# A change to a kernel

A Trainium2 kernel in Tile. Each change is traced through the code before it is run; then its result is given, and at the end why.

## The inputs

From the reference program:

~~~python
D_MODEL = 2048
BATCH = 1
SEQ = 512
DEPTH = 1
DEC_BATCH = 8
DEC_SEQ = 8
PAST_LEN = 1024
PAGE_SIZE = 128
N_RET_HEADS = 8
RET_DK = 128
RET_DV = 128
RET_CHUNK = 128
ROPE_BASE = 10000.0
N_DIFF_HEADS = 8
DIFF_D = 64
DIFF_DV = 2 * DIFF_D
Q_BLOCK = 128
N_BUCKETS = 32
MAX_EXACT = N_BUCKETS // 2
MAX_DISTANCE = 128
N_MEM = 256
N_XHEADS = 4
X_HEAD_DIM = 128
D_FF = -(-8 * D_MODEL // (3 * 256)) * 256
RMS_EPS = 1e-6
RET_W = N_RET_HEADS * RET_DV
DIFF_W = N_DIFF_HEADS * DIFF_DV
MIX_WIDTH = RET_W + DIFF_W
IN_COLS = (N_RET_HEADS * RET_DK, N_RET_HEADS * RET_DK, RET_W, RET_W,
           N_DIFF_HEADS * 2 * DIFF_D, N_DIFF_HEADS * 2 * DIFF_D, DIFF_W)
D_IN = sum(IN_COLS)
IN_SPLITS = tuple(int(v) for v in np.cumsum(IN_COLS)[:-1])
kernel_name = 'hymba_retention_diffattn_decoder_step'
~~~

The reference program's inputs, by name, type and shape:

~~~text
x_prompt: float32 [1, 512, 2048]
x_sample: float32 [8, 8, 2048]
cache_k: float32 [1, 80, 128, 8, 128]
cache_v: float32 [1, 80, 128, 8, 128]
state_ret: float32 [1, 8, 8, 128, 128]
cache_mem_k: float32 [1, 8, 256, 4, 128]
cache_mem_v: float32 [1, 8, 256, 4, 128]
page_table: int32 [8, 8]
mem_prompt: float32 [1, 256, 2048]
rel_bias: float32 [32, 8]
norm_pre_mix: float32 [1, 2048]
norm_post_mix: float32 [1, 2048]
norm_pre_x: float32 [1, 2048]
norm_post_x: float32 [1, 2048]
norm_pre_ffn: float32 [1, 2048]
norm_post_ffn: float32 [1, 2048]
norm_mem: float32 [1, 2048]
w_in: float32 [1, 2048, 7168]
w_out: float32 [1, 2048, 2048]
ret_gn: float32 [1, 1024]
diff_gn: float32 [1, 1024]
lam_q1: float32 [1, 64]
lam_k1: float32 [1, 64]
lam_q2: float32 [1, 64]
lam_k2: float32 [1, 64]
w_xq: float32 [1, 2048, 512]
w_xk: float32 [1, 2048, 512]
w_xv: float32 [1, 2048, 512]
w_xo: float32 [1, 512, 2048]
w_gate: float32 [1, 2048, 5632]
w_up: float32 [1, 2048, 5632]
w_down: float32 [1, 5632, 2048]
~~~

## The kernel

This version passes the check below. Parts that the changes do not touch are left out, as marked.

~~~python
import math
from contextlib import ExitStack
from types import SimpleNamespace
import numpy as np
import concourse.bacc as bacc
import concourse.bass as bass
import concourse.tile as tile
from concourse import mybir
from concourse._compat import with_exitstack
from concourse.bass_utils import run_bass_kernel_spmd
from concourse.masks import make_identity
F32 = mybir.dt.float32
# ... lines 13 to 20 left out
P = 128
D = 2048
KT = D // P
TP, NB, TS = 512, 8, 8
NS = NB * TS
T = TP + NS
HN = T // 2
# ... lines 28 to 30 left out
NMEM = 256
# ... lines 32 to 39 left out
GPM, GQM, GPX, GQX, GPF, GQF, GMEM, GRET, GDIF = 0, 16, 32, 48, 64, 80, 96, 112, 120
@with_exitstack
def step_kernel(ctx: ExitStack, tc: tile.TileContext, a: dict, o: dict):
    nc = tc.nc
    V, S, G, TE, SY = nc.vector, nc.scalar, nc.gpsimd, nc.tensor, nc.sync
    def act(out, in_, func, **kw):
        S.activation(out, in_, func, **kw)
    cp = ctx.enter_context(tc.tile_pool(name="cp", bufs=1))
    wp = ctx.enter_context(tc.tile_pool(name="wp", bufs=2))
    tg = ctx.enter_context(tc.tile_pool(name="tg", bufs=5))
    ap_ = ctx.enter_context(tc.tile_pool(name="acts", bufs=1))
    dp = ctx.enter_context(tc.tile_pool(name="dp", bufs=1, space=DRAM))
    ident = cp.tile([P, P], F32, name="ident")
    make_identity(nc, ident)
    ones = cp.tile([P, P], F32, name="ones")
    G.memset(ones, 1.0)
    epst = cp.tile([P, 1], F32, name="epst")
# ... lines 57 to 62 stand in the diff
    x2d = dp.tile([KT, P, T], F32, name="x2d")
    fd = dp.tile([FT - 8 * NFC, P, T], F32, name="fd")
    fo = dp.tile([NFC, 4, 7, P, T], F32, name="fo")
    def bank(name):
        return pa.tile([P, 512], F32, tag="a", name=name)
    def t576(name):
        return tg.tile([P, T], F32, tag="t576", name=name)
# ... lines 70 to 75 left out
    def wsplit(raw, name, n=1024):
        hi = wp.tile([P, 1024], F32R, tag="whi", name=f"wh_{name}")[:, :n]
        act(hi, raw, AF.Copy)
# ... lines 79 to 82 left out
    def wload(src, name, n=1024):
        return wsplit(wraw(src, name, n), name, n)
    def split(hi, lo, src, gain=None):
        if gain is None:
            act(hi, src, AF.Copy)
            V.tensor_tensor(lo, src, hi.bitcast(F32), ALU.subtract)
        else:
            act(hi, src, AF.Copy, scale=gain)
            V.scalar_tensor_tensor(lo, src, gain, hi.bitcast(F32), ALU.mult, ALU.subtract)
    def xhalves(hi, lo):
        return (hi[:, :HN], lo[:, :HN]), (hi[:, HN:], lo[:, HN:])
    def mm3(outs, w, x, start, stop):
        whi, wlo = w
        for i, (ws, xi) in enumerate(((whi, 0), (whi, 1), (wlo, 0))):
            for po, h in outs:
                TE.matmul(po, ws, x[h][xi], start=start and i == 0, stop=stop and i == 2)
    def dpair(name):
        t = pd.tile([P, 2, 512], F32, tag="d", name=name)
        outs = [(t[:, 0, :HN], 0), (t[:, 1, :HN], 1)]
        return outs, [(t[:, :, :HN], halves)]
    def apair(name, bk=None):
        t0, t1 = (bk or bank)(name + "a"), (bk or bank)(name + "b")
        outs = [(t0[:, :HN], 0), (t1[:, :HN], 1)]
        return outs, [(t0[:, :HN], lambda t: t[:, :HN]), (t1[:, :HN], lambda t: t[:, HN:T])]
    def gemm_block(src, xs, evac, name, order=None):
# ... lines 108 to 110 left out
        ws = None
        for i in range(nk):
            if i % 8 == 0:
                ws = wload(src[order[i] // 8], f"{name}_{i}")
            k = order[i]
            mm3(outs, (ws[0][:, k % 8, :], ws[1][:, k % 8, :]), xs[k], i == 0, i == nk - 1)
        evac(parts)
    def gemm_group(src, xs, evacs, name, order, prep, prs=None, pre=None, raw=None):
# ... lines 119 to 121 left out
        for c in range(KT // 2):
            ws = wload(src[c], f"{name}_{c}", nb * 2 * P)
# ... lines 124 to 126 left out
            for i in (2 * c, 2 * c + 1):
                k = order[i]
                for j in range(nb):
                    wi = 2 * j + i - 2 * c
                    mm3(prs[j][0], (ws[0][:, wi, :], ws[1][:, wi, :]), xs[k], i == 0, i == KT - 1)
# ... lines 132 to 138 left out
    def raw_evac(dst, parts, eng=0):
        for i, (ps, vw) in enumerate(parts):
            if i % 2 < eng:
                V.tensor_copy(vw(dst), ps)
            else:
                act(vw(dst), ps, AF.Copy)
    def bcast_rstd(accs, out, n, width, tag, bk=None, dve=True):
        accs = accs if isinstance(accs, list) else [accs]
        bk = bk or bank
        cw = next(c for c in (128, 96, 64) if width % c == 0)
        nch = width // cw
        pr = bk(f"{tag}_pr")
        for i in range(nch):
            for j, acc in enumerate(accs):
                TE.matmul(
                    pr[:cw, i : i + 1],
                    acc[:, i * cw : (i + 1) * cw],
                    ones[:, 0:1],
                    start=j == 0,
                    stop=j == len(accs) - 1,
                )
        r = cp.tile([P, 8], F32, tag="rsm", name=f"{tag}_r", bufs=2)
        act(r[:cw, :nch], pr[:cw, :nch], AF.Sqrt, scale=1.0 / n, bias=epst[:cw])
        V.reciprocal(r[:cw, :nch], r[:cw, :nch])
        if dve:
            V.tensor_tensor(
                out[:cw].rearrange("p (c j) -> p c j", j=cw),
                ident[:cw, :cw].unsqueeze(1).to_broadcast([cw, nch, cw]),
                r[:cw, :nch].unsqueeze(2).to_broadcast([cw, nch, cw]),
                ALU.mult,
            )
        else:
            for i in range(nch):
                act(out[:cw, i * cw : (i + 1) * cw], ident[:cw, :cw], AF.Copy, scale=r[:cw, i : i + 1])
        nh = (width + 511) // 512
        w = width // nh
        pbs = [bk(f"{tag}_ps{i}") for i in range(nh)]
        for i in range(nh):
            TE.matmul(pbs[i][:, :w], ones[:cw], out[:cw, i * w : (i + 1) * w], start=True, stop=True)
        for i in range(nh):
            o_ = out[:, i * w : (i + 1) * w]
            if i == nh - 1 and dve:
                V.tensor_copy(o_, pbs[i][:, :w])
            else:
                act(o_, pbs[i][:, :w], AF.Copy)
    SL = [f"ac{i}" for i in range(32)] + [f"sx{i}" for i in range(24)]
    spool = {}
    def slot(i, name, dtype=F32):
        pool = ap_ if i < 32 else spool["s2"]
        return pool.tile([P, T], dtype, tag=SL[i], name=name)
# ... lines 189 to 194 left out
    def opslot(op, st):
        return op * 8 + st
    O11, O2H, O2L, OAH, OAL, OBH, OBL = range(7)
# ... lines 198 to 201 left out
    def strassen_env(fp, fbank):
# ... lines 203 to 206 left out
        def w2(name):
            return fp.tile([P, 1024], F32, tag="wraw2", name=name, bufs=3)
# ... lines 209 to 215 left out
        def put_x(k, y, gain, b12=None):
# ... lines 217 to 226 left out
                p1 = hl(b12 or fp.tile([P, T], F32R, tag="b12", name=f"b12_{st}", bufs=2))
# ... lines 228 to 231 left out
        def build_t(st):
            b11, b12 = xgs[st][:, :HN], xgs[st][:, HN:]
            b21, b22 = xgs[st + 8][:, :HN], xgs[st + 8][:, HN:]
            ta = fp.tile([P, T], F32, tag="tt", name=f"ta{st}", bufs=2)
            tb = fp.tile([P, T], F32, tag="tt", name=f"tb{st}", bufs=2)
# ... lines 237 to 253 left out
        def strassen(b0, b1, nm, tfirst=False):
# ... lines 255 to 260 left out
            def prod(bk, w, op, first):
                for st in range(8):
                    for i, (wx, xi) in enumerate(((0, 0), (0, 1), (1, 0))):
                        TE.matmul(
# ... lines 265 to 269 left out
                            skip_group_check=True,
                        )
            def ctmp(name):
                return fp.tile([P, HN], F32, tag="ctmp", name=f"{name}{nm}", bufs=4)
# ... lines 274 to 289 left out
            def p2():
                prod(X, wsplit3(a12, f"p2{nm}"), O21, False)
                act(t0[:, :HN], X[:, :HN], AF.Copy)
# ... lines 293 to 306 left out
        return SimpleNamespace(ops=ops, hx=hx, w2=w2, put_x=put_x, build_t=build_t, strassen=strassen)
    with ExitStack() as pha:
# ... lines 309 to 314 left out
        kvd = dp.tile([NS, 8, 2 * P], F32, name="kvd")
        ph1 = pha.enter_context(ExitStack())
        spool["s2"] = ph1.enter_context(tc.tile_pool(name="s2a", bufs=1))
        fa = ph1.enter_context(tc.tile_pool(name="fa", bufs=1))
# ... lines 319 to 321 left out
        e1 = strassen_env(fa, fb1)
        acc = fa.tile([P, T], F32, name="acc0")
        def prep_x(k):
            xk = t576(f"x{k}")
            SY.dma_start(xk, a["xT"][k])
            e1.put_x(k, xk, gains[:, GPM + k : GPM + k + 1])
            if k == 0:
                act(acc, xk, AF.Square)
            else:
                act(xk, xk, AF.Square)
                V.tensor_tensor(acc, acc, xk, ALU.add)
        inr = [t576(f"inr{j}") for j in range(4)]
        gemm_group(
            a["w_in_g"],
            e1.hx,
# ... lines 337 to 343 left out
        for i in range(3):
            S.dma_start(rawd[i], inr[i])
        for st in range(8):
            e1.build_t(st)
# ... lines 348 to 352 left out
        TE.matmul(lps[:, :2], ones[:64], lamp, start=True, stop=True)
# ... lines 354 to 360 left out
        V.tensor_scalar(dgn, gains[:, GDIF : GDIF + 8], 1.0 - LAM_INIT, None, ALU.mult)
        pti = e1.w2("pti")[:, :64].bitcast(I32)
        SY.dma_start(pti, a["page_table"].to_broadcast([P, NB * NPG]))
        ptf = e1.w2("ptf")[:, :64]
# ... lines 365 to 368 left out
        V.tensor_copy(iof, io)
        idx = cA.tile([P, NB * NPG], U32, name="idx")
        V.tensor_scalar(idx, ptf, float(P), iof, ALU.mult, ALU.add)
        rb33 = cA.tile([33, 8], F32, name="rb33")
        SY.dma_start(rb33[:32], a["rel_bias"])
        G.memset(rb33[32:33, :], NEG)
        ohp = e1.w2("ohp")[:33, :BW]
# ... lines 376 to 381 stand in the diff
            TE.matmul(p0[:8], rb33, ohp[:, :512], start=True, stop=True)
            TE.matmul(p1[:8, : BW - 512], rb33, ohp[:, 512:], start=True, stop=True)
            act(row[:, :512], p0[:8], AF.Copy)
            act(row[:, 512:], p1[:8, : BW - 512], AF.Copy)
            SY.dma_start(br8d, row)
            for h in range(8):
                SY.dma_start(biasd[h], br8d[h : h + 1, :].to_broadcast([P, BW]))
        newm = cA.tile([P, 8], F32, name="newm")
        SY.dma_start(newm, a["newm"])
        selp = e1.w2("selp")[:, :128]
# ... lines 392 to 396 left out
        def gate_out(h, t):
            V.tensor_tensor(t, t, rstd, ALU.mult)
            act(t, t, AF.Silu)
            S.dma_start(gd[h], t)
        def fin_in(b, t):
            h = b % 8
            if b >= 48 or 40 <= b < 48:
                V.tensor_tensor(t, t, rstd, ALU.mult)
                S.dma_start(o["vT" if b >= 48 else "kT"][h], t)
            elif b >= 32:
                V.scalar_tensor_tensor(t, t, 0.125, rstd, ALU.mult, ALU.mult)
                S.dma_start(qd[h], t)
            elif b >= 24:
                gate_out(h, t)
            else:
                S.dma_start(rawd[RAW[b]], t)
        units = [(32 + h, 40 + h) for h in range(8)] + [(48 + 2 * i, 49 + 2 * i) for i in range(4)]
        units += [(25, 26), (27, 28), (4, 5), (6, 7)]
        for n, (b0, b1) in enumerate(units):
            steps = e1.strassen(a["w_in"][b0], a["w_in"][b1], f"in{n}")
            next(steps)
            if n == 0:
                bcast_rstd(acc, rstd, D, T, "rs0", fb1, dve=False)
                gate_out(0, inr[3])
# ... lines 421 to 426 stand in the diff
        pda = pha.enter_context(tc.tile_pool(name="pda", bufs=3, space=PSUM))
        paa = pha.enter_context(tc.tile_pool(name="paa", bufs=3, space=PSUM))
        pua = pha.enter_context(tc.tile_pool(name="pua", bufs=1, space=PSUM))
        pra = pha.enter_context(tc.tile_pool(name="pra", bufs=1, space=PSUM))
        def bank_a(name):
            return paa.tile([P, 512], F32, tag="a", name=name)
        def rbank(name):
            return pra.tile([P, 512], F32, tag="r", name=name)
        def half_block(src, xs, evac, name, order=NAT):
            ps = [None, None]
            NSP = 2
            for c in range(2):
# ... lines 439 to 442 left out
                for q in range(NSP):
                    n = 8 // NSP
                    sl = slice(q * n * P, (q + 1) * n * P)
                    split(hi[:, sl], lo[:, sl], raw[:, sl])
# ... lines 447 to 454 left out
        tA = pha.enter_context(tc.tile_pool(name="tA", bufs=2))
# ... lines 456 to 463 left out
        def kvt(name, w=1024):
            return tA.tile([P, 1024], F32, tag="kv", name=name, bufs=5)[:, :w]
        for st in range(8):
            t = t576(f"xh{st}")
            SY.dma_start(t[:, :HN], a["xT"][st][:, HN:])
            p1 = hl(slot(opslot(OAH, st), f"xh{st}", F32R))
            split(p1[0], p1[1], t[:, :HN], gains[:, GPM + st : GPM + st + 1])
            acts[st] = (e1.ops[O11][st], p1)
            acts[st + 8] = e1.hx[st + 8]
        qts = tA.tile([P, 8, NS], F32, name="qts", bufs=1)
        kts = tA.tile([P, 8, NS], F32, name="kts", bufs=1)
        vts = tA.tile([NS, 8, P], F32, name="vts", bufs=1)
        msb = tA.tile([P, 8, NS], F32, name="msb", bufs=1)
# ... lines 477 to 482 left out
        def prep_samples():
# ... lines 484 to 486 left out
            for g in range(2):
                pvs = sbank(f"vns{g}")
                for hh in range(4):
                    h = 4 * g + hh
                    SY.dma_start(msb[:, h, :], o["vT"][h][:, TP:])
                    TE.transpose(pvs[:NS, hh * P : (hh + 1) * P], msb[:, h, :], ident)
                V.tensor_copy(vts[:, 4 * g : 4 * g + 4, :].rearrange("p h v -> p (h v)"), pvs[:NS])
# ... lines 494 to 498 left out
        def prep_sample_bias():
# ... lines 500 to 507 left out
            for i in range(2):
# ... lines 509 to 511 left out
                V.tensor_tensor(
                    lt,
                    rb4.unsqueeze(2).to_broadcast([P, 8, 16]),
                    msel[:, i : i + 1, :].to_broadcast([P, 8, 16]),
# ... lines 516 to 534 left out
        def to_cols(on, nm, bk=None):
# ... lines 536 to 545 left out
        def diff_prompt(h):
# ... lines 547 to 562 left out
            pv = bank_a(f"vn{h}")
            for i in range(4):
                TE.transpose(pv[:, i * P : (i + 1) * P], v[:, i * P : (i + 1) * P], ident)
            vn = t512(f"vn{h}")
# ... lines 567 to 616 left out
        def sample_unit(b):
# ... lines 618 to 629 left out
            for c in range(2):
                ps = sbank(f"s{nm}_{c}")
                for c2 in range(4):
                    kc = kv_load(a["ck"], b * NPG + 4 * c + c2, f"k{nm}_{c}_{c2}")
                    for e in range(2):
                        for hp in range(4):
                            h = 2 * hp + e
                            TE.matmul(
# ... lines 638 to 642 left out
                                skip_group_check=True,
# ... lines 644 to 657 left out
            for e in range(2):
                for hp in range(4):
                    h = 2 * hp + e
                    TE.matmul(
# ... lines 662 to 666 left out
                        skip_group_check=True,
# ... lines 668 to 693 left out
            def ov(i, w, vals):
                for hp in range(4):
                    c0 = i * 64 + hp * 16
                    TE.matmul(
# ... lines 698 to 702 left out
                        skip_group_check=True,
# ... lines 704 to 769 left out
        def ret_head(h, q, k, v):
# ... lines 771 to 774 left out
            pk, pv = rbank(f"rkn{h}"), rbank(f"rvn{h}")
# ... lines 776 to 778 left out
            kn, vn = r512(f"rkn{h}"), r512(f"rvn{h}")
# ... lines 780 to 785 left out
            kvs = tA.tile([NS, 2 * P], F32, tag="kvs", name=f"kvs{h}", bufs=1)
# ... lines 787 to 848 left out
            for g in range(2):
                pg = pos[:, g * P : (g + 1) * P]
                s0 = tA.tile([P, 4, P], F32, tag="s0", name=f"s0_{h}_{g}", bufs=1)
                SY.dma_start(s0, a["state"][h][:, 4 * g : 4 * g + 4, :])
                TE.matmul(
# ... lines 854 to 858 left out
                    skip_group_check=True,
                )
                for j in range(4):
                    c0 = TP + 8 * (4 * g + j) - 24
                    TE.matmul(
# ... lines 864 to 868 left out
                        skip_group_check=True,
# ... lines 870 to 886 left out
            act(
# ... lines 888 to 890 left out
                scale=gcol,
            )
            return om
        def ret_gate(h, om):
# ... lines 895 to 906 left out
            S.dma_start(mixd[h], gt)
        prep_ret()
        for h in range(8):
# ... lines 910 to 918 left out
            elif h < 7:
                S.dma_start(omd[h - NGA], om)
        for h in range(NGA, 8):
            ret_gate(h, om)
    spool["s2"] = ctx.enter_context(tc.tile_pool(name="s2", bufs=1))
    y1 = ctx.enter_context(ExitStack())
    y1p = y1.enter_context(tc.tile_pool(name="y1", bufs=1))
    acc1 = y1p.tile([P, T], F32, name="acc1")
    rsb = y1p.tile([P, T], F32, name="rsb")
    ph2 = ExitStack()
    fb = ph2.enter_context(tc.tile_pool(name="fb", bufs=1))
    pf2 = ph2.enter_context(tc.tile_pool(name="pf2", bufs=8, space=PSUM))
    def fb2(name):
        return pf2.tile([P, 512], F32, tag="f", name=name)
    e3 = strassen_env(fb, fb2)
    def prep_mix(k):
        early = k % 8 == 0
        xg = t576(f"mxg{k}") if early else slot(opslot(OBH if k < 8 else OBL, k % 8), f"mxg{k}")
# ... lines 937 to 939 left out
    KO = list(range(KT - KEEP, KT)) + list(range(KT - KEEP))
    kept = {}
    def post_out(j, t):
        sq = acc1 if j == 0 else t576(f"osq{j}")
        act(sq, t, AF.Square)
        act(t, t, AF.Copy, scale=gains[:, GQM + j : GQM + j + 1])
        if j < KT - KEEP:
            S.dma_start(yd[j], t)
        else:
            kept[j] = t
        if j > 0:
            (V if j >= KT - 2 else G).tensor_tensor(acc1, acc1, sq, ALU.add)
    og = [t576(f"og{j}") for j in range(4)]
    gemm_group(
# ... lines 954 to 959 left out
        prs=[apair(f"wo{j}", fb2) for j in range(4)],
        raw=og,
    )
    for st in range(8):
# ... lines 964 to 966 left out
    for n in range(2, 8):
        steps = e3.strassen(a["w_out"][2 * n], a["w_out"][2 * n + 1], f"wo{n}", n == 7)
        next(steps)
        for i, t in enumerate(next(steps)):
            post_out(2 * n + i, t)
    xks = []
    for k in KO[:2]:
        t = t576("xk")
        SY.dma_start(t, a["xT"][k])
        xks.append(t)
    XS = [opslot(OAL, st) for st in range(8)] + [opslot(OBH, st) for st in range(8)]
    xr = []
    for k in range(KT):
        if k < KT - KEEP:
            t = slot(XS[k], f"xr{k}")
            SY.dma_start(t, yd[k])
# ... lines 983 to 989 stand in the diff
    pa = pctx.enter_context(tc.tile_pool(name="pa", bufs=3, space=PSUM))
    pu_ = pctx.enter_context(tc.tile_pool(name="pu", bufs=1, space=PSUM))
    m0 = ctx.enter_context(ExitStack())
    m0p = m0.enter_context(tc.tile_pool(name="m0", bufs=1))
    acc2 = m0p.tile([P, T], F32, name="acc2")
    def post_evac(dst, acc, g0):
        def mk(j):
            def f(parts):
                y = dst(j)
                sq = acc if j == 0 else t576(f"psq{g0}_{j}")
                for ps, vw in parts:
                    act(vw(sq), ps, AF.Square)
                for ps, vw in parts:
                    act(vw(y), ps, AF.Copy, scale=gains[:, g0 + j : g0 + j + 1])
                if j > 0:
# ... lines 1005 to 1045 stand in the diff
            SY.dma_start(t, src)
            V.tensor_tensor(y, y, t, ALU.add)
        else:
            G.dma_start(y, src, accum_op=ALU.add)
    def prep_b1(k):
        ym = xr[k]
        y = t576(f"ym{k}")
        V.tensor_tensor(y, ym, rsb, ALU.mult)
# ... lines 1054 to 1058 left out
        split(hi, lo, y, gains[:, GPX + k : GPX + k + 1])
        S.dma_start(x1d[k], y)
        if k == KO[0]:
            act(acc2, y, AF.Square)
        else:
            act(ym, y, AF.Square)
            V.tensor_tensor(acc2, acc2, ym, ALU.add)
    rsx = m0p.tile([P, T], F32, name="rsx")
    xqs = m0p.tile([P, XH, NS + 24], F32, name="xqs")
    G.memset(xqs[:, :, NS:], 0.0)
    xq = [None] * XH
    u0 = pu_.tile([P, 512], F32, tag="u", name="xq_u")
    a0 = bank("xq_3a")
    xprs = [dpair("xq_0"), dpair("xq_1"), apair("xq_2")]
    xprs.append(
# ... lines 1074 to 1080 left out
    def ev_xq_raw(h):
        def f(_):
            V.tensor_tensor(xq[h], xq[h], rsx, ALU.mult)
            V.tensor_copy(xqs[:, h, :NS], xq[h][:, TP:])
        return f
    gemm_group(
        a["w_xq_g"],
        acts,
        [ev_xq_raw(h) for h in range(XH)],
        "xq",
        KO,
        prep_b1,
        prs=xprs,
# ... lines 1094 to 1101 stand in the diff
    def cl(name):
        i = cll[cti[0] % len(cll)]
        cti[0] += 1
        return slot(i, name)[:, :512]
    def ct(name):
        i = ctl[cti[1] % len(ctl)]
        cti[1] += 1
        return slot(i, name)[:, :512]
    oact, oxs = [], []
    for h in range(XH):
        hi = slot(opslot(h, 4), f"oh{h}", F32R)
        lo = slot(opslot(h, 5), f"ol{h}", F32R)
        oact.append((hi, lo))
        oxs.append(xhalves(hi, lo))
    xos = m0p.tile([P, XH, NS], F32, name="xos")
    SC = 128.0**-0.5
    def small2(name, w):
        return m0p.tile([P, 8], F32, tag="sm2", name=name, bufs=8)[:, :w]
    def softmax_rows(ps, pr, n, nm):
        nmx, sm = small2(f"m{nm}", n), small2(f"z{nm}", n)
        V.tensor_reduce(nmx, ps, AX.X, ALU.max, negate=True)
        V.tensor_scalar(nmx, nmx, SC, None, ALU.mult)
        for j in range(n):
            act(pr[j], ps[:, j, :], AF.Exp, scale=SC, bias=nmx[:, j : j + 1], accum_out=sm[:, j : j + 1])
        V.reciprocal(sm, sm)
        return sm
    def cross_sample(b0):
        nm = f"s{b0}"
        kcs, vcs = [], []
        for j in range(2):
            kk, vv = [], []
            for i in range(2):
                t = cl(f"xkc{b0 + j}_{i}")
                SY.dma_start(t, a["cmk"][b0 + j, i])
                kk.append(t)
            for i in range(2):
                t = cl(f"xvc{b0 + j}_{i}")
                SY.dma_start(t, a["cmv"][b0 + j, i])
                vv.append(t)
            kcs.append(kk)
            vcs.append(vv)
        ps = pu_.tile([P, 512], F32, tag="u", name=f"xss{b0}")
        for j in range(2):
            for hh in range(XH):
                TE.matmul(
                    ps[32 * hh : 32 * hh + 32, j * NMEM : (j + 1) * NMEM],
                    xqs[:, hh, 8 * (b0 + j) : 8 * (b0 + j) + 32],
                    kcs[j][hh // 2][:, (hh % 2) * NMEM : (hh % 2 + 1) * NMEM],
# ... lines 1150 to 1154 left out
        sm = softmax_rows(psv, [pr[:, j * NMEM : (j + 1) * NMEM] for j in range(2)], 2, nm)
        prv = pr.rearrange("p (j k) -> p j k", j=2)
        V.tensor_tensor(prv, prv, sm.unsqueeze(2).to_broadcast([P, 2, NMEM]), ALU.mult)
        pt = bank(f"yt{b0}")
        for i in range(4):
            TE.transpose(pt[:, i * P : (i + 1) * P], pr[:, i * P : (i + 1) * P], ident)
        ptb = ct(f"ypt{b0}")
        act(ptb, pt, AF.Copy)
        po = bank(f"yo{b0}")
# ... lines 1164 to 1173 left out
                    )
        ob = ct(f"yob{b0}")[:, : 2 * P]
        V.tensor_copy(ob, po[:, : 2 * P])
        pt2 = bank(f"yt2{b0}")
        for j in range(2):
            TE.transpose(pt2[:, j * P : (j + 1) * P], ob[:, j * P : (j + 1) * P], ident)
        V.tensor_copy(
# ... lines 1181 to 1208 stand in the diff
            TE.matmul(
                ps[:, qb // 2, (qb % 2) * NMEM : (qb % 2 + 1) * NMEM],
                xq[h][:, qb * P : (qb + 1) * P],
                mkT[h],
                start=True,
                stop=True,
            )
        psv = ps.rearrange("p a (b k) -> p (a b) k", b=2)
        prs = [ct(f"xp{h}_{i}") for i in range(2)]
        sm = softmax_rows(psv, [prs[j // 2][:, (j % 2) * NMEM : (j % 2 + 1) * NMEM] for j in range(4)], 4, f"p{h}")
        pt = [bank(f"xt{h}_{k}") for k in range(2)]
        for i in range(2):
            prv = prs[i].rearrange("p (j k) -> p j k", j=2)
            V.tensor_tensor(
                prv, prv, sm[:, 2 * i : 2 * i + 2].unsqueeze(2).to_broadcast([P, 2, NMEM]), ALU.mult
            )
            for j in range(2):
                for k in range(2):
                    qb = 2 * i + j
                    TE.transpose(
                        pt[k][:, qb * P : (qb + 1) * P], prs[i][:, j * NMEM + k * P : j * NMEM + (k + 1) * P], ident
                    )
        pts = [ct(f"xpt{h}_{k}") for k in range(2)]
        act(pts[0], pt[0], AF.Copy)
        V.tensor_copy(pts[1], pt[1])
        po = bank(f"xo{h}")
        for k in range(2):
            TE.matmul(po, mvn[h][:, k * P : (k + 1) * P], pts[k], start=k == 0, stop=k == 1)
# ... lines 1237 to 1264 stand in the diff
        split(oact[h][0][:, TP:], oact[h][1][:, TP:], xos[:, h, :])
    m0.close()
    y1.close()
    fp = ctx.enter_context(tc.tile_pool(name="fp", bufs=1))
    acc3 = fp.tile([P, T], F32, name="acc3")
    acc4 = fp.tile([P, T], F32, name="acc4")
    rsf = fp.tile([P, T], F32, name="rsf")
    def w2(name):
        return fp.tile([P, 1024], F32, tag="wraw2", name=name, bufs=3)
    yslot = {}
    free = [opslot(op, 7) for op in range(7)] + [opslot(op, 6) for op in range(7)]
    for st in range(6, -1, -1):
        for k in (st, st + 8):
            yslot[k] = free.pop(0)
    yx = [None] * KT
# ... lines 1280 to 1285 stand in the diff
        if j % 2 == 0:
            ws = wload(a["w_xo"][j // 2], f"xo{j}")
        for k in range(XH):
# ... lines 1289 to 1299 stand in the diff
        y = t576(f"ym2_{k}")
        V.tensor_tensor(y, ym, rsf, ALU.mult)
        add_dram(y, x1d[k], k in (0, 8))
        e2.put_x(k, y, gains[:, GPF + k : GPF + k + 1])
        S.dma_start(x2d[k], y)
        if k == 0:
            act(acc4, y, AF.Square)
        else:
            act(ym, y, AF.Square)
            V.tensor_tensor(acc4, acc4, ym, ALU.add)
    def store_ops(p, f0, f1):
        c, st = divmod(p, 4)
        if c == NFC:
            S.dma_start(fd[2 * st], f0)
            S.dma_start(fd[2 * st + 1], f1)
            return
        def stage(name):
            return fp.tile([P, T], F32R, tag="b12", name=f"{name}_{p}", bufs=2)
        b11, b12, b21, b22 = f0[:, :HN], f0[:, HN:], f1[:, :HN], f1[:, HN:]
        ta = fp.tile([P, T], F32, tag="tt", name=f"fta{p}", bufs=2)
        tb = fp.tile([P, T], F32, tag="tt", name=f"ftb{p}", bufs=2)
        V.tensor_tensor(ta[:, :HN], b12, b11, ALU.subtract)
        V.tensor_tensor(ta[:, HN:], b22, ta[:, :HN], ALU.subtract)
        V.tensor_tensor(tb[:, :HN], b22, b12, ALU.subtract)
        V.tensor_tensor(tb[:, HN:], b21, ta[:, HN:], ALU.subtract)
        t = stage("s11")
        split(t[:, :HN], t[:, HN:], b11)
        S.dma_start(fo[c, st, 0], t.bitcast(F32))
        for e, src in ((1, f1), (3, ta), (5, tb)):
            hi, lo = stage(f"sh{e}"), stage(f"sl{e}")
            split(hi, lo, src)
            for i, x in enumerate((hi, lo)):
                S.dma_start(
# ... lines 1333 to 1335 left out
    g4 = [apair(f"gu{j}", fbank) for j in range(4)]
    gut = [t576(f"gu{j}") for j in range(4)]
    def ev_gate(i):
        def f(_):
            V.tensor_tensor(gut[2 * i], gut[2 * i], rsf, ALU.mult)
            act(gut[2 * i], gut[2 * i], AF.Silu)
        return f
    def ev_up(i):
        def f(_):
            u = gut[2 * i + 1]
            V.tensor_tensor(u, u, rsf, ALU.mult)
# ... lines 1347 to 1358 left out
    for st in range(8):
        e2.build_t(st)
    for p in range(1, FT // 2):
# ... lines 1362 to 1364 left out
        if p == 1:
            bcast_rstd(acc4, rsf, D, T, "rsf", fbank, dve=False)
# ... lines 1367 to 1370 left out
        for t in gs:
            V.tensor_tensor(t, t, rsf, ALU.mult)
# ... lines 1373 to 1376 left out
        for i in range(2):
            V.tensor_tensor(us[i], us[i], rsf, ALU.mult)
            V.tensor_tensor(us[i], us[i], gs[i], ALU.mult)
        store_ops(p, us[0], us[1])
    ORD = [O11, OAH, OAL, OBH, OBL, O2H, O2L]
    sfree = [opslot(op, st) for op in ORD for st in range(8)]
# ... lines 1383 to 1413 left out
        pool, tag, bufs = wtags[turn[0] % 6]
# ... lines 1415 to 1423 left out
    def down_unit(c, p, ops, sl=None):
# ... lines 1425 to 1438 left out
        def wx(raw, i):
# ... lines 1440 to 1448 left out
        def prod(bk, w, e, start):
            for st in range(4):
                for i, (wi, xi) in enumerate(((0, 0), (0, 1), (1, 0))):
                    TE.matmul(
# ... lines 1453 to 1457 left out
                        skip_group_check=True,
# ... lines 1459 to 1500 left out
    held = iter(ea[8:24])
    def w2r(name):
        return fp.tile([P, 1024], F32R, tag="wraw2", name=name, bufs=3)
# ... lines 1504 to 1546 left out
    for h in range(2):
        hs = cols[h]
        n = hs.stop - hs.start
        for j in range(KT):
# ... lines 1551 to 1554 left out
            pb = fbank(f"dl{h}_{j}")
# ... lines 1556 to 1567 left out
def _consts():
# ... lines 1569 to 1594 left out
    c["bdm"] = (np.arange(64)[:, None] % 32 // 8 == np.arange(4)[None, :]).astype(f4)
# ... lines 1596 to 1609 left out
    c["oh_s"] = ohs.reshape(2, 128, 136)
    ms = np.zeros((4, 32, 2, 16), f4)
    for t in range(8):
        for m in range(2):
            ms[t % 4, :, t // 4, m * 8 + t] = 1.0
    c["msel"] = ms.reshape(128, 2, 16)
# ... lines 1616 to 1626 left out
def _wblocks(w, rows=8):
    k, n = w.shape
    return np.ascontiguousarray(
        w.reshape(k // (rows * P), rows, P, n // P, P).transpose(3, 0, 2, 1, 4)
    )
def _wgroup(ws, order):
    w = np.stack([v.reshape(KT, P, P)[order] for v in ws])
    nb = len(ws)
    return np.ascontiguousarray(
        w.reshape(nb, KT // 2, 2, P, P).transpose(1, 3, 0, 2, 4).reshape(KT // 2, P, nb * 2, P)
    )
def kernel(**inp):
    n = {k: np.asarray(v) for k, v in inp.items()}
    perm = np.concatenate([np.arange(0, 128, 2), np.arange(1, 128, 2)])
    A = {}
    x = np.concatenate([n["x_prompt"][0], n["x_sample"].reshape(NS, D)], 0)
    A["xT"] = np.ascontiguousarray(x.T.reshape(KT, P, T))
    A["memT"] = np.ascontiguousarray(n["mem_prompt"][0].T.reshape(KT, P, NMEM))
    cols = []
    for nm in ("norm_pre_mix", "norm_post_mix", "norm_pre_x", "norm_post_x", "norm_pre_ffn", "norm_post_ffn", "norm_mem"):
        cols.append(n[nm][0].reshape(KT, P).T)
    cols.append(n["ret_gn"][0].reshape(8, P).T)
    cols.append(n["diff_gn"][0].reshape(8, P).T)
    A["gains"] = np.ascontiguousarray(np.concatenate(cols, 1))
    A["lam"] = np.ascontiguousarray(np.stack([n[k][0] for k in ("lam_q1", "lam_q2", "lam_k1", "lam_k2")], 1))
    A["page_table"] = np.ascontiguousarray(n["page_table"].reshape(1, NB * NPG))
    A["rel_bias"] = n["rel_bias"]
    A["rel_bias4"] = np.tile(n["rel_bias"], (4, 1))
    w = n["w_in"][0]
    pc = np.arange(w.shape[1])
    pc[:2048] = (np.arange(16)[:, None] * 128 + perm[None, :]).reshape(-1)
    w = w[:, pc]
    A["w_in"] = _wblocks(w)
    nat = list(range(KT))
    so = [k for s in range(8) for k in (s, s + 8)]
    A["w_in_g"] = _wgroup([w[:, j * P : (j + 1) * P] for j in (0, 8, 16, 24)], so)
    wo = n["w_out"][0]
    A["w_out_g"] = _wgroup([wo[:, j * P : (j + 1) * P] for j in range(4)], so)
    wq = n["w_xq"][0]
    A["w_xq_g"] = _wgroup([wq[:, j * P : (j + 1) * P] for j in range(4)], nat[14:] + nat[:14])
    wg, wu = n["w_gate"][0], n["w_up"][0]
# ... lines 1668 to 1675 stand in the diff
        n["w_xo"][0].reshape(4, P, 8, 2, P).transpose(2, 1, 3, 0, 4).reshape(8, P, 8, P)
    )
    wd = n["w_down"][0].reshape(FT, P, KT, P)
    A["w_down"] = np.ascontiguousarray(
        wd[: 8 * NFC].reshape(NFC, 4, 2, P, KT, P).transpose(0, 4, 3, 2, 1, 5).reshape(NFC, KT, P, 8, P)
    )
    A["w_down_l"] = np.ascontiguousarray(
        wd[8 * NFC :].reshape(4, P, 8, 2, P).transpose(2, 1, 3, 0, 4).reshape(8, P, 1024)
    )
    A["ck"] = np.ascontiguousarray(n["cache_k"][0].transpose(0, 3, 2, 1)).reshape(NPHYS * P, 1024)
    A["cv"] = np.ascontiguousarray(n["cache_v"][0]).reshape(NPHYS * P, 1024)
    A["state"] = np.ascontiguousarray(n["state_ret"][0][:, :, perm, :].transpose(1, 2, 0, 3))
    A["cmk"] = np.ascontiguousarray(
        n["cache_mem_k"][0].reshape(NB, NMEM, 2, 2, P).transpose(0, 2, 4, 3, 1).reshape(NB, 2, P, 512)
    )
    A["cmv"] = np.ascontiguousarray(n["cache_mem_v"][0].reshape(NB, 2, P, XH * P))
    A.update(_consts())
    outs = {
        "yT": (KT, P, T),
# ... lines 1695 to 1697 left out
        "rets": (8, P, NB, P),
        "memT": (8, P, NMEM),
    }
    nc = bacc.Bacc("TRN2", target_bir_lowering=False, num_devices=1)
    aps = {k: nc.dram_tensor(k, v.shape, mybir.dt.from_np(v.dtype), kind="ExternalInput").ap() for k, v in A.items()}
# ... lines 1703 to 1705 left out
    res = run_bass_kernel_spmd(nc, [A], core_ids=[0]).results[0]
    R = {k: np.asarray(res["o_" + k]) for k in outs}
    y = R["yT"].reshape(D, T).T
# ... lines 1709 to 1712 left out
    rs = R["rets"][:, inv].transpose(2, 0, 1, 3)
    mt = R["memT"].transpose(2, 0, 1)
    ac = np.ascontiguousarray
    return (
        ac(y[:TP])[None],
        ac(y[TP:]).reshape(NB, TS, D),
# ... lines 1719 to 1721 left out
        ac(mt[:, :4])[None, None],
        ac(mt[:, 4:])[None, None],
        ac(kt[TP:]).reshape(1, NB, TS, 8, P),
        ac(vt[TP:]).reshape(1, NB, TS, 8, P),
        ac(rs)[None],
    )
~~~

## The check

Each version is built for the chip and then run in the instruction-level simulator with its race detector on. The run must end, and the outputs must be finite and agree with the reference within bounds. A version can fail by a data race, a semaphore race, a deadlock, NaN or inf, wrong values, a read of memory that it has not written, or a refusal by the build. The simulator fills memory that was never written with NaN and refuses most reads of bytes that still belong to an earlier tile. Tile gives a tile its slot at its first write; tiles of one tag take their slots in the order in which the code first writes them, while other ready work may be reordered; a deadlock over slots is found when the kernel is built. The race detector takes semaphore waits and drains, with what follows from them, as order. Queue order serves between TensorE's matmuls and transposes, except in the row-tile case below; on another engine it does not order a compute instruction's write after an earlier compute instruction's read, whatever the distance. It also counts as data races, when nothing orders them, two engines on one PSUM bank and 32-partition quadrant, reads included; two matmuls from different row tiles of one tiling mode into one bank and quadrant; and two Pool instructions in which different Q7 cores both read or both write the same 16 partitions, the cores being counted from each operand's start partition. A wait on an engine's compute instruction covers its earlier compute instructions. Most reads of SBUF or PSUM bytes last written under another tensor's name are refused, padding included.

## Change 1, to the kernel above

~~~diff
--- before.py
+++ after.py
@@ -57,6 +57,7 @@
     G.memset(epst, EPS)
     gains = cp.tile([P, 128], F32, name="gains")
     SY.dma_start(gains, a["gains"])
+    mstd = cp.tile([P, 2], F32, name="mstd")
     mixd = dp.tile([KT, P, T], F32, name="mixd")
     x1d = dp.tile([KT, P, T], F32, name="x1d")
     yd = dp.tile([KT, P, T], F32, name="yd")
@@ -376,6 +377,16 @@
         SY.dma_start(ohp, a["oh_p"])
         biasd = [dp.tile([P, BW], F32, name=f"biasd{h}") for h in range(8)]
         br8d = dp.tile([8, BW], F32, name="br8d")
+        def prep_mem_sums():
+            ms = fa.tile([P, 4], F32, name="ms")
+            for i in range(4):
+                t = e1.w2(f"mn{i}")
+                SY.dma_start(t, a["memN"][i // 2][:, (i % 2) * 1024 : (i % 2 + 1) * 1024])
+                act(t, t, AF.Square, accum_out=ms[:, i : i + 1])
+            msv = ms.rearrange("p (i c) -> p i c", c=2)
+            V.tensor_tensor(mstd, msv[:, :, 0], msv[:, :, 1], ALU.add)
+            act(mstd, mstd, AF.Sqrt, scale=1.0 / D, bias=epst)
+            V.reciprocal(mstd, mstd)
         def prep_bias():
             row = e1.w2("brow")[:8, :BW]
             p0, p1 = fb1("bp0"), fb1("bp1")
@@ -421,6 +432,8 @@
             ts = next(steps)
             if n == 1:
                 prep_bias()
+            if n == 2:
+                prep_mem_sums()
             for b, t in zip((b0, b1), ts):
                 fin_in(b, t)
         ph1.close()
@@ -983,7 +996,41 @@
         else:
             t = kept[k]
         xr.append(t)
-    bcast_rstd(acc1, rsb, D, T, "rsb1", fb2)
+    kraw = [slot(opslot(OBH, 6 + i), f"kraw{i}")[:, :512] for i in range(2)]
+    kb = [fb2(f"memk{i}") for i in range(2)]
+    mact = [None] * KT
+    def mem_split(k, mt, t):
+        mhl = t[:, : 2 * NMEM].rearrange("p (i n) -> p i n", i=2)
+        split(mhl[:, 0, :], mhl[:, 1, :], mt, gains[:, GMEM + k : GMEM + k + 1])
+        mact[k] = ((mhl[:, 0, :], mhl[:, 1, :]),)
+    def mem_k_chunk(c):
+        ws = wload(a["w_mem_g"][c], f"memk{c}")
+        for k in (2 * c, 2 * c + 1):
+            mt = y1p.tile([P, NMEM], F32, tag="mt", name=f"mt{k}", bufs=2)
+            SY.dma_start(mt, a["memT"][k])
+            if k < 8:
+                t = fb.tile([P, T], F32R, tag=("b12", "tt")[k % 2], name=f"mhl{k}", bufs=2)
+            else:
+                t = slot(opslot(OBL, k % 8), f"mhl{k}", F32R)
+            mem_split(k, mt, t)
+        for k in (2 * c, 2 * c + 1):
+            for j in range(4):
+                wi = 2 * j + k % 2
+                for i, (wx, xi) in enumerate(((0, 0), (0, 1), (1, 0))):
+                    TE.matmul(
+                        kb[j // 2][:, (j % 2) * NMEM : (j % 2 + 1) * NMEM],
+                        ws[wx][:, wi, :],
+                        mact[k][0][xi],
+                        start=k == 0 and i == 0,
+                        stop=k == KT - 1 and i == 2,
+                        skip_group_check=True,
+                    )
+    for c in range(KT // 2):
+        if c == 2:
+            bcast_rstd(acc1, rsb, D, T, "rsb1", fb2)
+        mem_k_chunk(c)
+    for i in range(2):
+        act(kraw[i], kb[i], AF.Copy)
     ph2.close()
     pctx = ctx.enter_context(ExitStack())
     pd = pctx.enter_context(tc.tile_pool(name="pd", bufs=2, space=PSUM))
@@ -1005,41 +1052,44 @@
                     V.tensor_tensor(acc, acc, sq, ALU.add)
             return f
         return mk
-    macc = m0p.tile([P, NMEM], F32, name="macc")
     mrs = m0p.tile([P, NMEM], F32, name="mrs")
-    mact = []
     def prep_mem():
-        for k in range(KT):
-            mt = slot(opslot(OBL, k % 8), f"mt{k}")
-            SY.dma_start(mt[:, :NMEM], a["memT"][k])
-            mhl = slot(XS[k], f"mhl{k}", F32R)[:, : 2 * NMEM].rearrange("p (i n) -> p i n", i=2)
-            split(mhl[:, 0, :], mhl[:, 1, :], mt[:, :NMEM], gains[:, GMEM + k : GMEM + k + 1])
-            mact.append(((mhl[:, 0, :], mhl[:, 1, :]),))
-            if k == 0:
-                act(macc, mt[:, :NMEM], AF.Square)
-            else:
-                act(mt[:, NMEM : 2 * NMEM], mt[:, :NMEM], AF.Square)
-                V.tensor_tensor(macc, macc, mt[:, NMEM : 2 * NMEM], ALU.add)
+        for k in range(8):
+            mt = slot(XS[8 + k % 6], f"mtv{k}")[:, :NMEM]
+            SY.dma_start(mt, a["memT"][k])
+            mem_split(k, mt, slot(XS[k], f"mhlv{k}", F32R))
     mkT, mvn = [], []
+    def mem_k():
+        V.tensor_tensor(
+            mrs.rearrange("p (c j) -> p c j", c=2),
+            ident.unsqueeze(1).to_broadcast([P, 2, P]),
+            mstd.unsqueeze(2).to_broadcast([P, 2, P]),
+            ALU.mult,
+        )
+        pb = bank("mrs_ps")
+        TE.matmul(pb[:, :NMEM], ones, mrs, start=True, stop=True)
+        act(mrs, pb[:, :NMEM], AF.Copy)
+        for j in range(4):
+            t = m0p.tile([P, NMEM], F32, tag=f"mk{j}", name=f"mkv{j}")
+            V.tensor_tensor(t, kraw[j // 2][:, (j % 2) * NMEM : (j % 2 + 1) * NMEM], mrs, ALU.mult)
+            S.dma_start(o["memT"][j], t)
+            mkT.append(t)
     def mem_block(j):
         po = pd.tile([P, 2, 512], F32, tag="d", name=f"mem{j}")[:, 0, :NMEM]
         for kh in range(2):
-            ws = wload(a["w_mem"][j, kh], f"mem{j}_{kh}")
+            ws = wload(a["w_mem"][j - 4, kh], f"mem{j}_{kh}")
             for k8 in range(8):
                 k = kh * 8 + k8
                 mm3([(po, 0)], (ws[0][:, k8, :], ws[1][:, k8, :]), mact[k], k == 0, k == KT - 1)
-        t = m0p.tile([P, NMEM], F32, tag=f"mk{j}" if j < 4 else "mvt", name=f"mkv{j}")
+        t = m0p.tile([P, NMEM], F32, tag="mvt", name=f"mkv{j}")
         V.tensor_tensor(t, po, mrs, ALU.mult)
         S.dma_start(o["memT"][j], t)
-        if j < 4:
-            mkT.append(t)
-        else:
-            pv = bank(f"mvt{j}")
-            for i in range(2):
-                TE.transpose(pv[:, i * P : (i + 1) * P], t[:, i * P : (i + 1) * P], ident)
-            vn = m0p.tile([P, NMEM], F32, name=f"mvn{j}")
-            act(vn, pv[:, :NMEM], AF.Copy)
-            mvn.append(vn)
+        pv = bank(f"mvt{j}")
+        for i in range(2):
+            TE.transpose(pv[:, i * P : (i + 1) * P], t[:, i * P : (i + 1) * P], ident)
+        vn = m0p.tile([P, NMEM], F32, name=f"mvn{j}")
+        act(vn, pv[:, :NMEM], AF.Copy)
+        mvn.append(vn)
     def add_dram(y, src, direct):
         if direct:
             t = t576("xk")
@@ -1094,8 +1144,8 @@
         pre=lambda: bcast_rstd(acc2, rsx, D, T, "rsx"),
         raw=xq,
     )
+    mem_k()
     prep_mem()
-    bcast_rstd(macc, mrs, D, NMEM, "mrs")
     ctl = [opslot(op, st) for st in (1, 2, 3, 6) for op in range(4)]
     cll = [opslot(op, st) for st in (0, 7) for op in range(4)] + [opslot(OBL, st) for st in range(8)]
     cti = [0, 0]
@@ -1181,28 +1231,6 @@
             xos[:, :, 8 * b0 : 8 * b0 + 16].rearrange("p h (j t) -> p j h t", j=2),
             pt2[:, : 2 * P].rearrange("p (j h t) -> p j h t", j=2, h=XH)[:, :, :, 0:8],
         )
-    bdm = m0p.tile([NS, NB // 2], F32, name="bdm")
-    SY.dma_start(bdm, a["bdm"])
-    def state_update(h):
-        kv = m0p.tile([NS, 2 * P], F32, tag="kvs", name=f"kvs{h}", bufs=2)
-        SY.dma_start(kv, kvd[:, h, :])
-        s0 = m0p.tile([P, NB * P], F32, tag="s0", name=f"s0_{h}", bufs=2)
-        SY.dma_start(s0, a["state"][h].rearrange("p b v -> p (b v)"))
-        vbd = m0p.tile([NS, 512], F32, tag="vbd", name=f"vbd{h}", bufs=2)
-        V.tensor_tensor(
-            vbd.rearrange("p (b v) -> p b v", b=4),
-            kv[:, P:].unsqueeze(1).to_broadcast([NS, 4, P]),
-            bdm.unsqueeze(2).to_broadcast([NS, 4, P]),
-            ALU.mult,
-        )
-        pu = pd.tile([P, 2, 512], F32, tag="d", name=f"ru{h}")
-        for g in range(2):
-            rows = slice(32 * g, 32 * g + 32)
-            TE.matmul(pu[:, g, :], kv[rows, :P], vbd[rows], start=True, stop=True)
-        V.scalar_tensor_tensor(
-            s0, s0, (1.0 - 2.0 ** (-5.0 - h)) ** 8, pu.rearrange("p g n -> p (g n)"), ALU.mult, ALU.add
-        )
-        S.dma_start(o["rets"][h].rearrange("p b v -> p (b v)"), s0)
     def cross_prompt(h):
         ps = pd.tile([P, 2, 512], F32, tag="d", name=f"xs{h}")
         for qb in range(4):
@@ -1237,28 +1265,16 @@
         split(oact[h][0][:, :TP], oact[h][1][:, :TP], po)
     cross_sample(0)
     cross_sample(2)
-    mem_block(0)
     mem_block(4)
     cross_prompt(0)
-    state_update(0)
     cross_sample(4)
-    mem_block(1)
-    state_update(1)
     mem_block(5)
     cross_prompt(1)
-    state_update(2)
     cross_sample(6)
-    mem_block(2)
-    state_update(3)
     mem_block(6)
     cross_prompt(2)
-    state_update(4)
-    mem_block(3)
-    state_update(5)
     mem_block(7)
     cross_prompt(3)
-    state_update(6)
-    state_update(7)
     dsq = m0p.tile([P, 1], F32, name="dsq")
     act(dsq, epst, AF.Sqrt)
     for h in range(XH):
@@ -1280,6 +1296,30 @@
     def ydst(j):
         yx[j] = slot(yslot[j], f"yx{j}") if j in yslot else w2(f"yx{j}")[:, :T]
         return yx[j]
+    RS0 = [opslot(op, st) for st in (1, 2, 3) for op in range(5)] + [opslot(OAL, 4)]
+    kvt2 = [None]
+    bdm = fp.tile([NS, NB // 2], F32, name="bdm")
+    SY.dma_start(bdm, a["bdm"])
+    def state_update(h, bk):
+        if h % 2 == 0:
+            kvt2[0] = slot(opslot(OBL, h // 2), f"kvs{h}")[:NS, :512].rearrange("p (h c) -> p h c", h=2)
+            SY.dma_start(kvt2[0], kvd[:, h : h + 2, :])
+        kv = kvt2[0][:, h % 2, :]
+        vbd = slot(opslot(OBH, h % 4), f"vbd{h}")[:NS, :512]
+        V.tensor_tensor(
+            vbd.rearrange("p (b v) -> p b v", b=4),
+            kv[:, P:].unsqueeze(1).to_broadcast([NS, 4, P]),
+            bdm.unsqueeze(2).to_broadcast([NS, 4, P]),
+            ALU.mult,
+        )
+        for g in range(2):
+            s0 = slot(RS0[2 * h + g], f"s0_{h}_{g}")[:, :512]
+            SY.dma_start(s0, a["state"][h][:, 4 * g : 4 * g + 4, :].rearrange("p b v -> p (b v)"))
+            rows = slice(32 * g, 32 * g + 32)
+            pu = bk(f"ru{h}_{g}")
+            TE.matmul(pu, kv[rows, :P], vbd[rows], start=True, stop=True)
+            V.scalar_tensor_tensor(s0, s0, (1.0 - 2.0 ** (-5.0 - h)) ** 8, pu, ALU.mult, ALU.add)
+            S.dma_start(o["rets"][h][:, 4 * g : 4 * g + 4, :].rearrange("p b v -> p (b v)"), s0)
     mk = post_evac(ydst, acc3, GQX)
     for j in range(KT):
         outs, parts = dpair(f"xo_{j}")
@@ -1289,11 +1329,20 @@
             i = (j % 2) * 4 + k
             mm3(outs, (ws[0][:, i, :], ws[1][:, i, :]), oxs[k], k == 0, k == XH - 1)
         mk(j)(parts)
+        if j in (4, 7, 10, 13):
+            state_update((j - 4) // 3, bank)
     pctx.close()
     pf = ctx.enter_context(tc.tile_pool(name="pf", bufs=8, space=PSUM))
     def fbank(name):
         return pf.tile([P, 512], F32, tag="f", name=name)
-    bcast_rstd(acc3, rsf, D, T, "rsb2", fbank)
+    def fbank_ru(name):
+        if name == "rsb2_ps0":
+            state_update(4, fbank)
+            state_update(5, fbank)
+        return fbank(name)
+    bcast_rstd(acc3, rsf, D, T, "rsb2", fbank_ru)
+    state_update(6, fbank)
+    state_update(7, fbank)
     e2 = strassen_env(fp, fbank)
     def prep_b2(k):
         ym = yx[k]
@@ -1668,8 +1717,11 @@
     A["w_gu_g"] = _wgroup(
         [wg[:, :P], wu[:, :P], wg[:, P : 2 * P], wu[:, P : 2 * P]], so
     )
+    wk = n["w_xk"][0]
+    A["w_mem_g"] = _wgroup([wk[:, j * P : (j + 1) * P] for j in range(4)], nat)
+    A["memN"] = np.ascontiguousarray(n["mem_prompt"][0].reshape(2, P, D))
     A["w_out"] = _wblocks(n["w_out"][0])
-    A["w_mem"] = _wblocks(np.concatenate([n["w_xk"][0], n["w_xv"][0]], 1))
+    A["w_mem"] = _wblocks(n["w_xv"][0])
     A["w_gate"] = _wblocks(n["w_gate"][0])
     A["w_up"] = _wblocks(n["w_up"][0])
     A["w_xo"] = np.ascontiguousarray(
~~~

### Trace

1. Hunks in order.
- H1: new `mstd` [128,2] fp32 in `cp`.
- H2: `prep_mem_sums`: `ms` [128,4] in `fa`, four `wraw2` tiles loaded from `memN`, Square with `accum_out`, add, Sqrt, reciprocal into `mstd`.
- H3: it is called at `n == 2`.
- H4: `kraw` (slots OBH 6,7), `kb` (two `pf2` banks, tag "f", bufs 8), `mem_split`, `mem_k_chunk` (tag "mt" in `y1p`; `mhl` in `fb` tags "b12"/"tt" for k<8, OBL slots for k≥8); `bcast_rstd` moved to c==2; `kb` copied to `kraw`.
- H5: `macc` removed; `prep_mem` re-splits k=0..7; `mem_k` builds `mrs` from `mstd` and scales `kraw`; `mem_block` handles V only, `w_mem[j-4]`.
- H6: `mem_k()` before `prep_mem()`; `bcast_rstd(macc…)` removed.
- H7, H8: old `state_update`, its calls and `mem_block(0..3)` removed.
- H9, H10: new `state_update` on slots RS0, OBL, OBH; calls inside the xo loop and through `fbank_ru`.
- H11: host arrays `w_mem_g`, `memN`; `w_mem` holds `w_xv` only.

2. `prep_mem_sums`. `memN` is [2,128,2048]. i=0,1 load memory rows 0–127, columns 0:1024 and 1024:2048; i=2,3 load rows 128–255. `msv[:, i, c]` is `ms[:, 2i+c]`, so `mstd[p,i]` is the sum of squares of row 128i+p. All four `ms` columns are written before the add. `wraw2` has 3 bufs and each tile is finished after its Square, so rotation proceeds. `accum_out` on ScalarE into SBUF fp32 is legal. This hunk is consistent.

3. `mem_k`, first half. `mrs[p, c*128+j] = ident[p,j]*mstd[p,c]`; the `ones` matmul sums over p, giving column c*128+j = `mstd[j,c]` on every partition, the rstd of row 128c+j. The output is 256 fp32 columns, inside one bank. Correct.

4. Slots in H4. OBH=5, OBL=6: `kraw` takes slots 46, 47; `mhl` k≥8 takes 48..55. `XS` = 32..39 then 40..47. The host order `nat[14:] + nat[:14]` matches `KO` with KEEP=2, so `xr` uses `XS[0..13]` = 32..45. Slots 46, 47 do not clash with `xr`. In `prep_mem`, `XS[8 + k % 6]` gives 40..45 (k=6 → 40, k=7 → 41), also clear of `kraw`, and `mhlv` takes 32..39, written after the last `ym` reads in `prep_b1`. The slots of `hi, lo` in `prep_b1` are left out.

5. Lifetime of `mact[8..15]`. They sit in 48..55 and are read by `mem_block(4)` to `mem_block(7)`, k = 8..15. `cll` = [0,8,16,24,7,15,23,31] + [48..55], unchanged by the diff. Run `cl`: `cross_sample(0)` takes 2×(2+2) = 8 tiles, indices 0..7. `cross_sample(2)` takes indices 8..15, slots 48..55. The code order is `cross_sample(0)`, `cross_sample(2)`, `mem_block(4)`. Question: can `xkc2_0` obtain slot 48? Tag `SL[48]` has one buffer if pool `s2` has `bufs=1`, which is printed. The holder `mhl8` is released after its last reader, a matmul in `mem_block(7)`. In the passing code these slots held only the short-lived `mt` tiles, and `mact` sat in `XS`.

6. Does the wait in step 5 form a cycle? `cross_sample(2)` is delayed until `mem_block(7)` has read `mact[8..15]`. Other ready work may be reordered, so the question is whether `mem_block(4..7)` needs anything ordered behind `cross_sample(2)`. Tiles of one tag are first written in code order. `cross_sample(2)` writes `pt = bank("yt2")`, tag "a" in `pa`, which depends on the scores and so on `kcs` in slots 48, 49, 52, 53. `mem_block(4)` writes `pv = bank("mvt4")`, also tag "a", later in code, so `mvt4` follows `yt2`, `yo2` and `yt22`. Next, `t = m0p.tile(tag="mvt")`: `m0p` has `bufs=1`; `mkv4` is read by the transposes into `mvt4`, so `mkv5` cannot be written before them. `po` of `mem5` is read by the write of `mkv5`, so it stays held. Tag "d" has 2 bufs, in order `mem4`, `xs0`, `mem5`, `xs1`, `mem6`, `xs2`, `mem7`. `mem4` can be released after `mkv4` is written. `xs0` is released after its softmax writes `prs = ct(...)`.

7. Follow tag "d". `mem5` holds one buffer until `mkv5` is written, which waits on `mvt4`, which waits on `yt2`. The other buffer may pass `xs0` → `xs1` → `mem6` at best. `mem6` is released only when `mkv6` is written, which follows `mkv5` in tag "mvt". Both buffers are then held by `mem5` and `mem6`, and `xs2` and `mem7` get none. So `mem_block(7)` never reads `mact[8..15]`, slot 48 is never released, `xkc2_0` is never loaded, `yt2` is never written. The cycle: `xkc2_0` → release of `mhl8` → `mem7` matmuls → "d" buffer → `mkv5` → `mvt4` transposes → tag order behind `yt2` → `xkc2_0`. It holds on every schedule. One dependence remains: the printed `cll` line is diff context, and lines after `cti = [0, 0]` run straight into `cl`, so nothing reassigns it. `mact[8..15]` are not rewritten, since `prep_mem` loops over `range(8)`.

8. PSUM flags on `kb`. `start=k == 0 and i == 0` holds for each j. At k=0: j=0 starts columns 0:256 of `kb[0]` and adds two terms; j=1 starts columns 256:512 of the same bank. The Trainium skill, "PSUM — Partial Sum Buffer", states that a first matmul clears the written-bits of the whole bank on the quadrants it writes, so an open group's next matmul overwrites. Matmuls issue in program order per that page. At k=1, i=0, j=0 overwrites the k=0 sum; likewise j=2 in `kb[1]`. Heads 0 and 2 of K lose the k=0 term out of 16: finite wrong values, certain if the kernel runs.

9. `fb` tags. "b12" takes k=0,2,4,6 and "tt" k=1,3,5,7, 2 bufs each; every tile is last read in its own chunk, as `prep_mem` replaces `mact[0..7]`. `kb` holds 2 of 8 banks and `bcast_rstd` needs 3. Rotation proceeds. `ws[wx][:, wi, :]` needs a 3-D view that the left-out lines of `wsplit` decide; `gemm_group` indexes the same result in three dims with `wi = 2j + parity`, matching `_wgroup`.

10. New `state_update`. RS0 has 16 entries for index 2h+g ≤ 15: slots 1,9,17,25,33,…,36. `yslot` uses st 7 and 6 only; `oact` uses `opslot(h,4/5)` for h<4, so 36 is free after `mhlv4`. `kvs` slots 48..51, `vbd` 40..43. The two row-tile matmuls (rows 0:32, 32:64) write separate live bank tiles. `kvd` is written in left-out lines before `pha` closes. In `fbank_ru` the "f" order is `pr`, four `ru` tiles, `ps0`, `ps1`: seven of eight. No fault shows here.

11. Removed blocks. `macc` has no remaining reader; `mkT` is filled by `mem_k` before `cross_prompt(0)`. The removed `mt` loads were the only users of 48..55 before `cll`.

12. Weighing. Two faults are certain: the slot cycle of steps 5–7 and the overwritten sums of step 8. A deadlock over slots is found when the kernel is built, before any value is computed, so it is met first. The forecast is a deadlock; wrong values would follow only if the cycle were absent.

Verdict before the run: it deadlocks (chance of passing: 2 in 100).

### Result

The version deadlocked.

~~~text
DeadlockException: Deadlock detected!
Tile xkc2_0_14472 (needed by I-14473, InstDMACopy from kernel.py::1185) is waiting for a slot of tag 'sx16' of pool 's2' (bufs=1); all of that tag's slots are held by mhl8_13538.
Tile xkc2_1_14474 (needed by I-14475, InstDMACopy from kernel.py::1185) is waiting for a slot of tag 'sx17' of pool 's2' (bufs=1); all of that tag's slots are held by mhl9_13543.
Tile xvc2_0_14476 (needed by I-14477, InstDMACopy from kernel.py::1189) is waiting for a slot of tag 'sx18' of pool 's2' (bufs=1); all of that tag's slots are held by mhl10_13578.
Tile xvc2_1_14478 (needed by I-14479, InstDMACopy from kernel.py::1189) is waiting for a slot of tag 'sx19' of pool 's2' (bufs=1); all of that tag's slots are held by mhl11_13583.
Tile xkc3_0_14480 (needed by I-14481, InstDMACopy from kernel.py::1185) is waiting for a slot of tag 'sx20' of pool 's2' (bufs=1); all of that tag's slots are held by mhl12_13618.
Tile xkc3_1_14482 (needed by I-14483, InstDMACopy from kernel.py::1185) is waiting for a slot of tag 'sx21' of pool 's2' (bufs=1); all of that tag's slots are held by mhl13_13623.
Tile xvc3_0_14484 (needed by I-14485, InstDMACopy from kernel.py::1189) is waiting for a slot of tag 'sx22' of pool 's2' (bufs=1); all of that tag's slots are held by mhl14_13658.
Tile xvc3_1_14486 (needed by I-14487, InstDMACopy from kernel.py::1189) is waiting for a slot of tag 'sx23' of pool 's2' (bufs=1); all of that tag's slots are held by mhl15_13663.
Tile s0_2_0_15506 (needed by I-15507, InstDMACopy from kernel.py::1317) is waiting for a slot of tag 'sx1' of pool 's2' (bufs=1); all of that tag's slots are held by mhlv1_14366.
Tile s0_4_1_15721 (needed by I-15722, InstDMACopy from kernel.py::1317) is waiting for a slot of tag 'sx2' of pool 's2' (bufs=1); all of that tag's slots are held by mhlv2_14371.
[cut]
~~~

## Trying a fix

Steps 5 to 7 found the deadlock: xkc2_0 to xvc3_1 want sx16 to sx23, held by mhl8 to mhl15. The sample caches need slots outside OBL; OBH is idle by then. Step 8 found the bank clear in kb that zeroes nothing but drops heads 0 and 2's k=0 term.

~~~diff
--- before.py
+++ after.py
@@ -1022,5 +1022,5 @@
                         ws[wx][:, wi, :],
                         mact[k][0][xi],
-                        start=k == 0 and i == 0,
+                        start=k == 0 and i == 0 and j % 2 == 0,
                         stop=k == KT - 1 and i == 2,
                         skip_group_check=True,
@@ -1148,5 +1148,5 @@
     prep_mem()
     ctl = [opslot(op, st) for st in (1, 2, 3, 6) for op in range(4)]
-    cll = [opslot(op, st) for st in (0, 7) for op in range(4)] + [opslot(OBL, st) for st in range(8)]
+    cll = [opslot(op, st) for st in (0, 7) for op in range(4)] + [opslot(OBH, st) for st in range(8)]
     cti = [0, 0]
     def cl(name):
~~~

Slots 40 to 47 hold only mtv and kraw, both last read before any value block, so xkc2_0 waits on nothing behind itself; mem7 then frees 48 to 55 and 32 to 39. Each kb bank is cleared once, and its odd head overwrites clear bits. The risks are a reordering of the two first matmuls, which need the same operands, and a fault in left-out lines or the cut message. It looks small. Chance of passing: 82 in 100.

The patched version passed the check.

The pass confirms that both faults are gone for the check; the patched version was not run on a chip. The patch cures the cycle: `cll` keeps 16 slots, and no part of the change is given up. "Slots 40 to 47 hold only mtv and kraw" is true only of the last holders: `xr[8..13]` sat in 40 to 45 before. The `start` line was not tested alone. Shortening `cll` to its first eight slots would also avoid the held ones.

## Why change 1 failed

Tile's rule decides the deadlock: tiles of one tag are first written in code order, so `mvt4` follows `yt2`. In the passing kernel the same `cll` line was safe: the last tiles in the OBL slots before it were the `mt` tiles, finished within `prep_mem`.

For `kb` the rule is the one of the Trainium skill's page on PSUM: one clearing matmul per bank and quadrant, after which the other group finds its bits clear and overwrites.

On a chip. The build stops while the instructions are being ordered, so no program exists and nothing reaches a chip.

The trace in hindsight. Steps 5 to 7 decided it; the message confirms `xkc2_0` waiting on `mhl8`, and the same wait for all eight slots.

Step 5 says the OBL slots "held only the short-lived `mt` tiles", and step 11 calls the `mt` loads "the only users of 48..55 before `cll`"; `prep_mix` also takes `opslot(OBL, k % 8)` for k = 9..15, slots 49..55. Steps 6 and 7 let `xs0` and `xs1` pass and end with `mem5` and `mem6` in both "d" buffers. They miss tag "sm2", whose write order puts the softmax of `xs0` behind that of `cross_sample(2)`, so by the code `xs0` and `mem5` hold them. The cycle stands either way.

Step 8's second fault never reached a run by itself: the build stopped first, and the patched version no longer has it. Steps 4, 9 and 10 rested in part on left-out lines (the `hi, lo` slots, `wsplit`, `kvd`); the patched version's pass eases those doubts for the simulator.

To carry over. When a change gives a single-buffer slot a longer-lived tile, list every later user of that tag, unchanged lists such as `cll` included, and check whether the holder's last reader sits behind that user, through data or through the write order of another tag.
